# A change to a kernel

A Trainium2 kernel in raw Bass. Each change is traced through the code before it is run; then its result is given, and at the end why.

## The inputs

From the reference program:

~~~python
D_MODEL = 1024
BATCH = 1
SEQ = 512
DEPTH = 2
GRID_W = 64
CTX_LEN = 256
MIX_W = D_MODEL
DA_HEAD_DIM = 64
DA_W = MIX_W // 2
DA_HEADS = DA_W // (2 * DA_HEAD_DIM)
FN_W = MIX_W - DA_W
FN_GROUPS = 4
FN_GW = FN_W // FN_GROUPS
Q_BLOCK = 128
ROPE_THETA = 10000.0
ROPE_AXIS_DIM = DA_HEAD_DIM // 2
HY_FILTER_EMB = 33
HY_FILTER_HIDDEN = 64
HY_DECAY_TARGET = 1e-2
HY_FAST_DECAY = 0.3
HY_SLOW_DECAY = 1.5
FFN_HIDDEN = ((8 * D_MODEL // 3 + 127) // 128) * 128
N_MOD = 6
LN_EPS = 1e-5
F32 = jnp.float32
N_MIXERS = 2
N_HEADS = 8
HEAD_DIM = D_MODEL // N_HEADS
CHUNK = 64
N_GROUPS = 4
EXPERTS_PER_GROUP = 8
N_EXPERTS = N_GROUPS * EXPERTS_PER_GROUP
TOP_K = 2
D_EXPERT = D_MODEL // 2
MOE_BLOCK = 128
EPS = 1e-6
_drawn_inputs = setup_inputs
def setup_inputs(seed=0):
    out = dict(first_inputs(seed))
    for name, value in second_inputs(seed + 1).items():
        if name != "x":
            out[name + "_2"] = value
    return out
def setup_inputs(seed=0):
    import zlib
    import numpy as np
    out = dict(_drawn_inputs(seed))
    spreads = {}
    factors = {'ffn_conv_b': 3.782,
     'da_lam_q2': 2.94,
     'da_subln_g': 8.0,
     'hy_conv_b': 3.182,
     'hy_f_b1': 3.11,
     'hy_f_freq': 4.501,
     'ctx_2': 3.297,
     'c_ctx_2': 4.459,
     'onorm_a_2': 3.862}
    for name, (base, spread) in spreads.items():
        noise = np.random.default_rng([zlib.crc32(name.encode()), seed]).standard_normal(out[name].shape)
        drawn = base * np.exp(spread * noise) if base else spread * noise
        out[name] = jnp.asarray(drawn.astype(out[name].dtype))
    for name, factor in factors.items():
        out[name] = (out[name] * factor).astype(out[name].dtype)
    return out
~~~

## The kernel

This version passes the check below. Parts that the changes do not touch are left out, as marked.

~~~python
import math
from contextlib import ExitStack
import numpy as np
import concourse.bass as bass
from concourse import mybir
F32 = mybir.dt.float32
F32R = mybir.dt.float32r
I32 = mybir.dt.int32
U32 = mybir.dt.uint32
ALU = mybir.AluOpType
ACT = mybir.ActivationFunctionType
AX = mybir.AxisListType
# ... lines 13 to 15 left out
KD = D // P
T = 512
TC = 256
# ... lines 19 to 26 left out
NTC = TC // P
NTA = NT + NTC
KEYS = TC + T
# ... lines 30 to 36 left out
_VECTORS = (
    [(f"mod_b{i}", 48) for i in range(2)]
    + [(f"{n}{i}", 8) for n in ("ln1_g", "ln1_b", "ln2_g", "ln2_b") for i in range(2)]
# ... lines 40 to 56 left out
def _const_layout():
    at = 0
    for name, n in (("ident", P), ("ones", P), ("one_over_d", P), ("one_over_p", P), ("swap", P),
# ... lines 60 to 65 left out
def _constants():
# ... lines 67 to 73 left out
    put("one_over_d", 1.0 / D)
# ... lines 75 to 113 left out
    out = {"const": c, "masks": masks, "rope": rope, "fm_cs": cs, "fm_l": fl, "hy_fwd": fwd, "hy_pair": pair,
           "hy_back": back, "hy_z": z, "hy_decay": decay}
    return {k: np.ascontiguousarray(v, dtype=np.float32) for k, v in out.items()}
class Core:
    def __init__(self, nc, d, stack):
        self.nc, self.d = nc, d
        self.stack = stack
        parts = (("fixed", 0, RING0), ("ring", RING0, W0), ("work", W0, ARENA))
        with ExitStack() as names:
            self.typed = {n: names.enter_context(nc.sbuf_tensor(n + "_rounded", [P, b - a], F32R)) for n, a, b in parts}
        self.areas = [(a, b, stack.enter_context(nc.sbuf_tensor(n, [P, b - a], F32))) for n, a, b in parts]
        self.ps = stack.enter_context(nc.psum_tensor("psum", [P, 8, 512], F32))
        self.kept = {}
        self.stage_end = self.sem("stage_end")
        self.slab_in = [self.sem(f"slab_in{i}") for i in range(SLOTS)]
        self.slab_out = [self.sem(f"slab_out{i}") for i in range(SLOTS)]
        self.slabs = []
        self.arrivals = [0] * SLOTS
        self.norms = self.centred = 0
        self.x = self.view(X0, KD, T)
        self.h = self.view(H0, KD, T)
        self.hc = self.view(HC0, KD, TC)
    def shared(self, name, n):
        if name not in self.kept:
            self.kept[name] = [self.sem(name), 0]
        s, base = self.kept[name]
        self.kept[name][1] += n
        return s, base
# ... lines 142 to 160 left out
    def const(self, name):
        a, n = _CONST_COLS[name]
        return self.columns(CONST0 + a, n)
# ... lines 164 to 172 left out
    def ada(self, layer, what, m):
        a = ADA0 + 64 * layer + 8 * what + m
# ... lines 175 to 198 left out
RING0 = HC0 + KD * TC
# ... lines 200 to 207 left out
    def __init__(self, core):
        self.c = core
# ... lines 210 to 214 left out
class Load(Stage):
    def __init__(self, core):
        super().__init__(core)
        self.loaded, _ = core.shared("loaded", 64)
    def scalar(self, act):
        c, d = self.c, self.c.d
        act.dma_start(c.view(CONST0, NCONST), d["const"]).then_inc(self.loaded, 16)
# ... lines 222 to 231 left out
class ContextFetch:
    def __init__(self, core):
        self.c = core
        self.loaded, self.base = core.shared("loaded", 16)
    def fetch(self, act):
        act.dma_start(self.c.hc, self.c.d["ctx2_t"].rearrange("(k p) t -> p k t", p=P)).then_inc(self.loaded, 16)
    def wait(self, act):
        act.wait_ge(self.loaded, self.base + 16)
class Modulation(Stage):
    def __init__(self, core, layer, w, bias, cond, cond_ctx, acc=None, slabs=(0, 12)):
        super().__init__(core)
        self.layer, self.bias, self.w = layer, bias, w
        self.acc = W0 if acc is None else acc
        self.first, self.slabs = slabs[0], slabs[1] - slabs[0]
        self.jobs = [[(cond, 4 * s)] + ([(cond_ctx, 48 + 4 * s)] if cond_ctx and s < 4 else []) for s in range(*slabs)]
        self.n = []
        if acc is None:
            for s in range(self.slabs):
                self.add_slab()
        self.summed, self.base = core.shared("mod_summed", self.before(self.slabs))
        self.turned, _ = core.shared("mod_turned", self.before(self.slabs))
# ... lines 253 to 257 left out
    def vector_slab(self, dve, s):
# ... lines 259 to 269 left out
        for k in range(1, KD):
            dve.drain()
            for cond, acc in pairs:
                ins = dve.scalar_tensor_tensor(out=acc, in0=w[:, k, :], scalar=c.par(cond, k), in1=acc,
                                               op0=ALU.mult, op1=ALU.add)
                if k == KD - 1:
                    ins.then_inc(self.summed, 1)
        c.used(dve.drain(), self.n[s])
    def tensor_slab(self, pe, s):
        c = self.c
        q = self.before(s)
        for i, (_, col) in enumerate(self.jobs[s]):
            pe.wait_ge(self.summed, self.base + q + i + 1)
            for j in range(4):
                ins = pe.matmul(c.ps[:, 7, col + j:col + j + 1], c.view(self.acc + 512 * ((q + i) % 4) + 128 * j, P),
                                c.const("ones")[:, 0:1], start=True, stop=True)
            ins.then_inc(self.turned, 1)
    def finish(self, dve):
        c = self.c
        dve.wait_ge(self.turned, self.base + self.before(self.slabs))
        out = c.view(ADA0 + 64 * self.layer, 64)
# ... lines 291 to 307 left out
class Gains(Stage):
    def __init__(self, core, layer, gain, what):
        super().__init__(core)
        self.args = layer, gain, what
    def vector(self, dve):
        layer, gain, what = self.args
        v = self.c.view(ADA0 + 64 * layer + 8 * what, 8)
        dve.tensor_tensor(v, v, self.c.pars(gain), ALU.mult)
class Norm(Stage):
    def __init__(self, core, src, dst, tokens, centre, scale, shift, scratch=None, after=None):
        super().__init__(core)
        self.scratch = W0 if scratch is None else scratch
        self.src, self.dst, self.t, self.centre = src, dst, tokens, centre
        self.scale, self.shift = scale, shift
        self.after, self.next = after, None
        self.pe, self.pe0 = core.shared("norm_pe", 2 if centre else 1)
        self.dve, self.dve0 = core.shared("norm_dve", (KD if centre else 0) + 1 + KD)
        self.act, self.act0 = core.shared("norm_act", KD + 1)
        if centre:
            self.mean_done, self.dve_inv = self.pe0 + 1, self.dve0 + KD + 1
        else:
            self.mean_done, self.dve_inv = None, self.dve0 + 1
        self.var_done = self.pe0 + (2 if centre else 1)
        self.tiles, self.tiles0 = core.shared("x_tile", KD)
        self.root = core.view(self.scratch + 512 * KD, tokens)
        self.bank = 1 if centre else 0
        self.behind = 1 if centre else UNITS + 1
    def follow(self, stage, first):
        self.next, self.first = stage, first
    def wait_tile(self, eng, k):
        if self.after:
            eng.wait_ge(self.tiles, self.after.tiles0 + k + 1)
# ... lines 340 to 344 left out
    def mean_tile(self, pe, k):
        self.wait_tile(pe, k)
        ins = pe.matmul(self.c.ps[:, 0, 0:self.t], self.c.const("one_over_d"), self.src[:, k, :],
# ... lines 348 to 350 left out
    def var_tile(self, pe, k):
        pe.wait_ge(self.act, self.act0 + k + 1)
        ins = pe.matmul(self.c.ps[:, self.bank, 0:self.t], self.c.const("one_over_d"),
# ... lines 354 to 356 left out
    def tensor(self, pe):
        c = self.c
        began = self.after is not None and self.after.leads
# ... lines 360 to 387 left out
    def square(self, act, k):
        if not self.centre:
            self.wait_tile(act, k)
        src = self.dst if self.centre else self.src
        act.activation(self.c.view(self.scratch + 512 * k, self.t), src[:, k, :], ACT.Square).then_inc(self.act, 1)
    def scalar(self, act):
# ... lines 394 to 396 left out
        for k in range(KD):
            if self.centre:
                act.wait_ge(self.dve, self.dve0 + k + 1)
                self.square(act, k)
            elif self.after is None or not self.after.leads or k >= KD - UNITS - 1:
                self.square(act, k)
# ... lines 403 to 405 left out
        for k in range(KD):
# ... lines 407 to 412 left out
            ins.then_inc(self.tiles, 1)
            if self.next:
                act.wait_ge(self.tiles, self.tiles0 + k + 1)
# ... lines 416 to 424 left out
        ins = pe.matmul(out, c.rounded(w), c.rounded(x), start=(start and i == 0), stop=(stop and i == 2))
    return ins
class Parts:
    def __init__(self, core, src, src_high, count, units):
        self.c = core
        self.src = [(v[:, k, :], h[:, k, :]) for v, h in zip(src, src_high) for k in range(KD)]
        self.units = units
        self.raised, self.raised0 = core.shared("parts_raised", len(self.src))
        self.cut, self.cut0 = core.shared("parts_cut", len(self.src) + 1)
        self.made, self.made0 = core.shared("parts_high", count)
        self.low, self.low0 = core.shared("parts_low", count - 1)
# ... lines 436 to 450 left out
    def make_high(self, act, u, w, full, done):
        if full:
            act.wait_ge(full, done)
# ... lines 454 to 464 left out
    def first_two(self, pe, outs, ws):
        self.ready(pe, 0)
        self.ready(pe, 1)
        last = []
        for k in range(KD):
            self.ready_source(pe, k)
            x, x_high = self.src[k]
            last = [three(self.c, pe, outs[u], self.unit_high(u)[:, k, :], ws[u][:, k, :], x_high, x,
                          k == 0, k == KD - 1) for u in range(2)]
        return last
# ... lines 475 to 484 left out
class Project(Stage):
    def __init__(self, core, w, src, gate, keep, room):
        super().__init__(core)
        self.gate, self.keep = gate, keep
        self.norm, self.leads, self.route = None, True, None
        self.tiles, self.tiles0 = core.shared("x_tile", KD)
        self.n = [core.slab(k_slab(w, 512 * s, 512 * s + 512)) for s in range(2)]
        self.full, self.base = core.shared("tile_full", KD)
        self.parts = Parts(core, [src], [core.view(room, KD, T)], KD, unit_ring(core, room + KD * T, UNITS))
# ... lines 494 to 505 left out
    def scalar(self, act):
        c = self.c
        if self.route:
            self.route.fetch(act)
# ... lines 510 to 514 left out
        for m in range(UNITS, KD):
# ... lines 516 to 518 left out
            if not self.norm.centre and m > UNITS:
                self.norm.square(act, m - UNITS - 1)
    def vector(self, dve):
# ... lines 522 to 530 left out
        for m in range(KD):
# ... lines 532 to 534 left out
            dve.scalar_tensor_tensor(out=c.x[:, m, :], in0=c.ps[:, m, :], scalar=self.gate(m),
                                     in1=c.x[:, m, :], op0=ALU.mult, op1=ALU.add).then_inc(self.tiles, 1)
# ... lines 537 to 550 left out
class AttentionIn(Stage):
    BESIDE = [2, 5, 8, 12, 14, 17, 19, 20]
    def __init__(self, core, side):
        super().__init__(core)
        self.side = side
        w = core.d["da_w_in"][0]
        self.n = {}
        for s, kind in enumerate("qkfv"):
            at = 512 * "qkvf".index(kind)
            self.n[kind] = core.slab(k_slab(w, at, at + 512))
            for _ in range((1, 2, 2, 3)[s]):
                side.add_slab()
        self.rope_in, self.swapped, self.table = core.sem("rope_in"), core.sem("rope_swapped"), core.sem("rope_table")
        self.tiles = [("q", m) for m in range(4)] + [("k", m) for m in range(4)] + [("kc", m) for m in range(4)]
        self.tiles += [("f", m) for m in range(4)] + [("v", t) for t in range(NTA)]
        self.full, self.base = core.shared("tile_full", len(self.tiles))
        self.free, self.freed = core.shared("tile_used", len(self.tiles))
        self.h_high, self.hc_high = core.view(A_HIGH, KD, T), core.view(A_V + 512 * NTC, KD, TC)
        self.v_high = core.view(A_UNIT, KD, 512)
        self.parts = Parts(core, [core.h, core.hc], [self.h_high, self.hc_high], 16, unit_ring(core, A_UNIT, 4))
# ... lines 571 to 582 left out
    def tensor(self, pe):
        c = self.c
        def swap(r):
            pe.wait_ge(self.rope_in, r + 1)
            pe.matmul(c.ps[:, 4 + r % 2, :], c.const("swap"), c.view(A_RAW + 512 * (r % 2), T),
                      start=True, stop=True).then_inc(self.swapped, 1)
        for i, (kind, m) in enumerate(self.tiles):
# ... lines 590 to 601 left out
            else:
                u = {"q": 0, "k": 4, "kc": 4, "f": 8}[kind] + m
                x_high, x, n = (self.hc_high, c.hc, TC) if kind == "kc" else (self.h_high, c.h, T)
# ... lines 605 to 638 left out
    def vector(self, dve):
# ... lines 640 to 642 left out
        def rotate(r):
            m = r % 4
            dst = c.view(A_Q + T * m, T) if r < 4 else c.view(A_K + KEYS * m + TC, T)
# ... lines 646 to 651 left out
        for i, (kind, m) in enumerate(self.tiles):
# ... lines 653 to 659 left out
            elif kind == "kc":
                dve.tensor_copy(c.view(A_K + KEYS * m, TC), ps[:, 0:TC]).then_inc(self.free, 1)
# ... lines 662 to 672 left out
class Attention(Stage):
    TILES = HEADS * NT
    def __init__(self, core):
        super().__init__(core)
        self.lam_in = core.shared("att_lam_in", 0)[0]
        (self.lam_prod, self.lam_sum, self.lam_exp, self.scores, self.negmax, self.exp,
         self.probs, self.turned, self.copied, self.out, self.kept, self.std, self.scaled, self.opened) = (
            core.sem("att_" + n) for n in ("lam_prod", "lam_sum", "lam_exp", "scores", "negmax",
                "exp", "probs", "turned", "copied", "out", "kept", "std", "scaled", "opened"))
        self.tables = core.sem("fm_table")
        self.lam4 = core.view(A_SMALL, 4)
        self.lamp = core.view(A_SMALL + 4, 2)
        self.lame = core.view(A_SMALL + 6, 2)
        self.lamc = core.view(A_SMALL + 8, 1)
        self.mxs = core.view(A_SMALL + 40, 2, 2)
        self.nms = core.view(A_SMALL + 12, 2, 2)
        self.sms = core.view(A_SMALL + 16, 2, 2)
        self.gain = core.view(A_SMALL + 20, 1)
        self.ms = core.view(A_SMALL + 22, self.TILES)
        self.raw = core.view(A_RAW_OUT, self.TILES, P)
        self.cs = core.view(A_FM, 256)
        self.l = core.view(A_FM + 256, 2, NT, T)
# ... lines 695 to 741 left out
    def tensor(self, pe):
        c = self.c
        pe.wait_ge(self.lam_prod, 1)
        pe.matmul(c.ps[:, 7, 0:2], c.const("ones")[0:64, :], self.lamp[0:64, :], start=True, stop=True)\
# ... lines 746 to 751 left out
        for i in range(self.TILES):
# ... lines 753 to 756 left out
            for kt in range(NTA):
                if kt == 4 and i:
                    pe.wait_ge(self.kept, i)
                ins = pe.transpose(c.ps[:, 6 + kt // 4, P * (kt % 4):P * (kt % 4) + P],
                                   self.e(i, 0)[:, P * kt:P * kt + P], c.const("ident"))
# ... lines 762 to 816 left out
    def turn(self, pe):
        for h in range(HEADS):
            pe.wait_ge(self.scaled, h + 1)
            for t in range(NT):
                ins = pe.transpose(self.c.ps[:, h, P * t:P * t + P], self.raw[:, NT * h + t, :], self.c.const("ident"))
# ... lines 822 to 826 left out
class FourierMix(Stage):
    def __init__(self, core, attention):
        super().__init__(core)
        self.attention = attention
        self.full, self.free, self.done = (core.sem("fm_" + n) for n in ("full", "free", "done"))
        self.cs, self.l = attention.cs, attention.l
        self.ab = core.view(A_K, NT, 4, 256)
    def tensor(self, pe):
# ... lines 835 to 844 left out
        for g in range(4):
# ... lines 846 to 851 left out
            ins.then_inc(self.done, 1)
    def vector(self, dve):
# ... lines 854 to 859 left out
        for g in range(4):
            if g == 2:
                self.attention.finish(dve)
            dve.wait_ge(self.done, g + 1)
# ... lines 864 to 874 left out
class FfnIn(Stage):
    def __init__(self, core, i, side):
# ... lines 877 to 889 left out
        self.tiles = [(s, q) for s in range(NF // 2) for q in range(4)]
# ... lines 891 to 895 left out
    def unit(self, j):
        s, q = self.tiles[j]
# ... lines 898 to 903 left out
    def tensor(self, pe):
        c = self.c
        for j, (s, q) in enumerate(self.tiles):
# ... lines 907 to 920 left out
    def scalar(self, act):
        c, i = self.c, self.i
        def make_high(j, done):
            if j < 2 * NF:
                if j % 4 == 0:
                    c.arrived(act, self.n[j // 4])
                self.parts.make_high(act, j, self.unit(j), self.full if done else None, done)
        make_high(2, 0)
        for j, (s, q) in enumerate(self.tiles):
# ... lines 930 to 944 left out
    def vector(self, dve):
# ... lines 946 to 949 left out
        for j, (s, q) in enumerate(self.tiles):
# ... lines 951 to 967 left out
class FfnOut(Stage):
    def __init__(self, core, i, gate):
        super().__init__(core)
        self.gate, self.leads, self.ahead = gate, False, None
        self.tiles, self.tiles0 = core.shared("x_tile", KD)
        w = core.d["ffn_w_out"][i]
        self.n = [core.slab(row_slab(w, 512 * s, min(512 * s + 512, FFN))) for s in range(6)]
        self.full, self.base = core.shared("tile_full", KD)
        self.cut, self.cut0 = core.shared("parts_cut", NF)
        self.low, self.low0 = core.shared("parts_low", NF)
        self.made, self.made0 = core.shared("parts_high", NF)
        self.free, self.free0 = core.shared("parts_free", NF - 1)
        self.raised, self.raised0 = core.shared("parts_raised", NF)
# ... lines 981 to 1003 left out
    def scalar(self, act):
        c = self.c
        for kt in range(NF):
# ... lines 1007 to 1012 left out
            if kt == 8 and self.ahead:
                self.ahead.fetch(act)
    def vector(self, dve):
# ... lines 1016 to 1023 left out
        for m in range(KD):
            dve.wait_ge(self.full, self.base + m + 1)
            dve.scalar_tensor_tensor(out=c.x[:, m, :], in0=c.ps[:, m, :], scalar=self.gate(m),
                                     in1=c.x[:, m, :], op0=ALU.mult, op1=ALU.add).then_inc(self.tiles, 1)
# ... lines 1028 to 1038 left out
class HyenaFilter(Stage):
    def __init__(self, core):
        super().__init__(core)
        (self.inputs, self.tables, self.lin, self.reduced, self.sine, self.raw, self.windowed,
         self.absolute, self.summed, self.sumdiff, self.spec, self.spec_out) = (
            core.sem("hyf_" + n) for n in ("inputs", "tables", "lin", "reduced", "sine", "raw", "windowed",
                "absolute", "summed", "sumdiff", "spec", "spec_out"))
# ... lines 1046 to 1058 left out
        self.abs, self.total = core.view(HC0, 2, D), core.view(Y_BUF, D)
        core.hy_norm = core.view(ADA0 + 256 - 16, KD)
        self.k = core.view(Y_K, 2, NT, D)
    def fetch(self, act):
        d, s = self.c.d, self.inputs
        act.dma_start(self.z[0:33, :], d["hy_z"]).then_inc(s, 16)
        w4 = d["hy_f_w4"][0].rearrange("p (a b n) -> p a b n", a=2, b=2)
        for b in range(2):
            cols, rows = slice(HID * b, HID * b + HID), slice(HID * b, HID * b + HID)
            act.dma_start(self.w1[0:33, cols], d["hy_f_w1"][0]).then_inc(s, 16)
            act.dma_start(self.w23[0:HID, 0, cols], d["hy_f_w2"][0]).then_inc(s, 16)
            act.dma_start(self.w23[0:HID, 1, cols], d["hy_f_w3"][0]).then_inc(s, 16)
            act.dma_start(self.w4[rows], w4[:, :, b, :]).then_inc(s, 16)
            for i, n in enumerate(("hy_f_b1", "hy_f_b2", "hy_f_b3", "hy_f_freq")):
                act.dma_start(self.vec[rows, i:i + 1], d[n].rearrange("a (p b) -> (a p) b", b=1)).then_inc(s, 16)
    def scalar(self, act):
# ... lines 1075 to 1077 left out
        for layer in range(3):
            act.wait_ge(self.reduced, layer + 1)
            act.activation(self.hid, self.arg, ACT.Sin).then_inc(self.sine, 1)
        for i in range(2 * NT):
# ... lines 1082 to 1084 left out
            if i >= 2:
                act.wait_ge(self.summed, i - 1)
            act.activation(self.abs[:, i % 2, :], src, ACT.Abs).then_inc(self.absolute, 1)
    def vector(self, dve):
# ... lines 1089 to 1092 left out
        for layer in range(3):
            dve.wait_ge(self.lin, layer + 1)
            dve.tensor_scalar(arg, c.ps[:, 0, :], self.vec[:, layer:layer + 1], freq, ALU.add, ALU.mult)
# ... lines 1096 to 1122 left out
        for j in range(8):
# ... lines 1124 to 1134 left out
            if j == 0:
                dve.tensor_copy(self.total, self.abs[:, 0, :]).then_inc(self.summed, 1)
            else:
                dve.tensor_tensor(self.total, self.total, self.abs[:, j % 2, :], ALU.add).then_inc(self.summed, 1)
# ... lines 1139 to 1141 left out
    def tensor(self, pe):
# ... lines 1143 to 1145 left out
        for layer in range(2):
            pe.wait_ge(self.sine, layer + 1)
            pe.matmul(c.ps[:, 0, :], self.w23[0:HID, layer, :], self.hid[0:HID, :], start=True, stop=True)\
# ... lines 1149 to 1172 left out
        pe.wait_ge(self.summed, 2 * NT)
        for m in range(KD):
            ins = pe.matmul(c.ps[:, 7, m:m + 1], self.total[:, P * m:P * m + P], c.const("ones")[:, 0:1],
# ... lines 1176 to 1179 left out
    def __init__(self, core, side):
        super().__init__(core)
        self.side = side
        w = core.d["hy_w_in"][0]
        self.order = [m for part in (1, 2, 0) for m in range(8 * part, 8 * part + 8)]
        self.n = []
        side.add_slab()
        for s in range(6):
            self.n.append(core.slab(k_slab(w, P * self.order[4 * s], P * self.order[4 * s] + 512)))
            side.add_slab()
            if s < 5:
                side.add_slab()
        self.full, self.full0 = core.shared("tile_full", 24)
        self.centre, self.centre0 = core.shared("tile_centre", 24)
        self.conv, self.conv0 = core.shared("tile_used", 24)
        self.parts = Parts(core, [core.h], [core.view(Y_TAB, KD, T)], 24, unit_ring(core, HC0, 2))
# ... lines 1196 to 1256 left out
class HyenaConv(Stage):
    def __init__(self, core):
        super().__init__(core)
        (self.table, self.turned, self.turned_out, self.spec, self.prod, self.y, self.y_out) = (
            core.sem("hyc_" + n) for n in ("table", "turned", "turned_out", "spec", "prod", "y", "y_out"))
        self.v, self.x0 = core.view(Y_HB, KD, T), core.view(Y_HF, KD, T)
        self.vt = core.view(Y_VT, NT, D)
        self.tab = core.view(Y_TAB, 2, NT, T)
        self.k = core.view(Y_K, 2, NT, D)
        self.back = core.view(HC0, 2, 2, T)
        self.made = core.view(Y_BUF, 4, T)
        core.mix = self.x0
# ... lines 1269 to 1271 left out
    def tensor(self, pe):
        c = self.c
        for i in range(8):
# ... lines 1275 to 1277 left out
            for m in range(4):
                ins = pe.transpose(c.ps[:, i % 4, P * m:P * m + P], self.v[:, 4 * half + m, P * t:P * t + P],
                                   c.const("ident"))
# ... lines 1281 to 1353 left out
    def __init__(self, core):
        super().__init__(core)
        w = core.d["w_in_b_2"][0]
        self.order = [m for part in (1, 2, 0) for m in range(8 * part, 8 * part + 8)]
        self.n = [core.slab(k_slab(w, P * self.order[4 * s], P * self.order[4 * s] + 512)) for s in range(6)]
        self.full, self.full0 = core.shared("tile_full", 24)
        self.free, self.free0 = core.shared("tile_used", 24)
        self.parts = Parts(core, [core.h], [core.view(B_END, KD, T)], 24, unit_ring(core, B_END + KD * T, UNITS))
# ... lines 1362 to 1445 left out
class DeltaGates:
    def __init__(self, core):
        self.c = core
        self.n = core.slab(k_slab(core.d["w_in_a_2"][0], 4 * D, 4 * D + 32))
        (self.rows, self.full, self.sigmoid, self.shifted, self.soft, self.gate, self.turned) = (
            core.sem("gate_" + n) for n in ("rows", "full", "sigmoid", "shifted", "soft", "gate", "turned"))
        self.rowed, self.rowed0 = core.shared("route_rowed", 1)
        v = core.view
        self.g, self.beta, self.gcum = v(G_G, NTA, 16), v(G_BETA, NTA, 16), v(G_GC, NTA, 16)
        self.t1, self.t2 = v(G_T1, NTA, 16), v(G_T2, NTA, 16)
        self.alog, self.dt = v(G_ROW, 16), v(G_ROW + 16, 16)
        self.kept = v(G_LANE + LANE, KEYS)
        self.ba = core.ps[:, 2, 0:32 * NTA].rearrange("p (t n) -> p t n", n=32)
    def fetch(self, act):
        c, d = self.c, self.c.d
        act.dma_start(self.alog, d["a_log_a_2"].rearrange("a b c -> (a b c)").partition_broadcast(P)).then_inc(self.rows, 16)
        act.dma_start(self.dt, d["dt_bias_a_2"].rearrange("a b c -> (a b c)").partition_broadcast(P)).then_inc(self.rows, 16)
        act.dma_start(c.view(G_MASK, 14 * P), d["masks"]).then_inc(self.rows, 16)
    def tile(self, pe, k, ctx):
        c = self.c
        src, bank, n = (c.hc, 1, TC) if ctx else (c.h, 0, T)
# ... lines 1467 to 1470 left out
        dve.tensor_copy(self.kept[0:32, :], self.c.pair(0, KEYS)[0:32, :]).then_inc(self.rowed, 1)
    def turn(self, pe):
        c = self.c
        pe.wait_ge(self.rowed, self.rowed0 + 1)
        for t in range(NTA):
            at = T + P * t if t < NTC else P * (t - NTC)
            ins = pe.transpose(c.ps[:, 2, 32 * t:32 * t + 32], self.kept[0:32, at:at + P], c.const("ident")[0:32, 0:32])
        ins.then_inc(self.turned, 1)
    def row(self, v):
        return v.unsqueeze(1).to_broadcast([P, NTA, 16])
    def shift(self, dve):
        dve.wait_ge(self.rows, 48)
        dve.wait_ge(self.turned, 1)
        dve.tensor_tensor(self.t1, self.ba[:, :, 16:32], self.row(self.dt), ALU.add).then_inc(self.shifted, 1)
    def rates(self, act):
        act.wait_ge(self.rows, 48)
        act.activation(self.alog, self.alog, ACT.Exp)
        act.wait_ge(self.shifted, 1)
        act.activation(self.t2, self.t1, ACT.Abs)
        act.drain()
        act.activation(self.t2, self.t2, ACT.Exp, scale=-1.0)
        act.drain()
        act.activation(self.t2, self.t2, ACT.Ln, bias=self.c.eps(2)).then_inc(self.soft, 1)
        act.activation(self.beta, self.ba[:, :, 0:16], ACT.Sigmoid).then_inc(self.sigmoid, 1)
    def decay(self, dve):
        dve.wait_ge(self.soft, 1)
        dve.scalar_tensor_tensor(out=self.t1, in0=self.t1, scalar=0.0, in1=self.t2, op0=ALU.max, op1=ALU.add)
        dve.drain()
        dve.tensor_tensor(self.t1, self.t1, self.row(self.alog), ALU.mult)
        dve.drain()
        dve.tensor_scalar(self.g, self.t1, -1.0, None, ALU.mult).then_inc(self.gate, 1)
    def sum(self, pe):
        pe.wait_ge(self.gate, 1)
        pe.matmul(self.c.ps[:, 3, 0:96], self.c.const("cum_f"), self.c.view(G_G, 96), start=True, stop=True)
        pe.matmul(self.c.ps[:, 3, 96:192], self.c.const("cum_b"), self.c.view(G_G, 96), start=True, stop=True)\
            .then_inc(self.turned, 1)
    def keep_sums(self, dve):
        dve.wait_ge(self.sigmoid, 1)
        dve.wait_ge(self.turned, 2)
        for b in range(2):
# ... lines 1511 to 1522 stand in the diff
        return self.c.view(G_LANE + (512 * KD + 256 * k if ctx else 512 * k), TC if ctx else T)
# ... lines 1524 to 1534 stand in the diff
            self.gates.tile(pe, k, False)
        self.heads.project(pe, 0, 0, range(KD))
        for k in range(KD):
            pe.wait_ge(self.tiles, self.tiles0 + KD + k + 1)
            self.gates.tile(pe, k, True)
# ... lines 1540 to 1551 stand in the diff
        act.activation(self.root_c, c.ps[:, 3, 0:TC], ACT.Sqrt, bias=c.eps(1)).then_inc(self.squared, 1)
# ... lines 1553 to 1566 stand in the diff
            act.wait_ge(self.tiles, self.tiles0 + KD + k + 1)
            heads.lift(act, k, True)
    def vector(self, dve):
        c, heads, full = self.c, self.heads, self.gates.full
        def normed(i, root, src, dst):
            dve.wait_ge(self.squared, self.squared0 + 2 * KD + i + 1)
            dve.reciprocal(root, root)
            dve.drain().then_inc(self.normed, 1)
            for k in range(KD + 2):
                if k < KD:
                    dve.tensor_tensor(dst[:, k, :], src[:, k, :], root, ALU.mult).then_inc(self.normed, 1)
# ... lines 1578 to 1583 stand in the diff
class DeltaHeads(Stage):
    PER = {"slab": 64, "full": 6, "centre": 5, "conv": 5, "silu": 5, "square": 3, "sumsq": 4,
           "std": 2, "root": 2, "unit": 2, "turned": 2, "turned_out": 2, "cols": 2, "rows": 2, "grown": 2, "tt": 2, "eg": 1,
           "flat": 2, "kk": 3, "qk": 1, "m1": 2, "side": 1, "mt": 10, "a": 12, "a_out": 24, "x": 12, "upd": 13,
           "z": 12, "r": 12, "vn": 12, "vn_out": 13, "vnd": 12, "su": 12, "s": 13, "o": 1,
           "end": 3}
    def __init__(self, core, gates):
        super().__init__(core)
        self.gates = gates
        self.s = {n: core.sem("dn_" + n) for n in self.PER}
        v = core.view
        self.z, self.q, self.k, self.v = v(G_Z, T), v(G_Q, T), v(G_K, KEYS), v(G_V, KEYS)
        self.kt, self.vt = v(G_KT, NTA, P), v(G_VT, NTA, P)
        self.g, self.beta, self.gcum, self.kd, self.gl = (v(G_COL + 12 * i, 2, NTA) for i in range(5))
        self.eg, self.bg = v(G_EG, 2, NTA), v(G_EG + 12, 2, NTA)
        self.kz = v(G_VT, KEYS)
        self.settled = core.shared("expert_settled", 0)[0]
        self.order = [[0, 1, 2, 3, 4, 5], [1, 0, 5, 4, 3, 2]]
        self.o = v(G_O, T)
        self.taps = v(G_TAPS, 3, 3)
        self.z_now = v(G_MIX + KD * T, T)
        self.root = v(G_MIX + KD * T + T, 14)
        core.mix = v(G_MIX, KD, T)
        self.before = len(core.slabs)
        slots = [RING0 + SLOT * ((self.before + i) % SLOTS) for i in range(SLOTS)]
        self.slab_high = v(slots[1], 4, KD, P)
        self.src = {False: (v(slots[2], KD, T), core.h, T), True: (v(slots[3] + KD * TC, KD, TC), core.hc, TC)}
        self.raised, self.raised0 = core.shared("parts_raised", 2 * KD)
        self.cut, self.cut0 = core.shared("parts_cut", 2 * KD)
        self.made, self.made0 = core.shared("parts_high", 4 * DHEADS)
        self.low, self.low0 = core.shared("parts_low", 4 * DHEADS)
    def weight_high(self, act, h, part):
        self.wait(act, h, "slab", 64)
        high(self.c, act, self.slab_high[:, part], self.slab_dst()[:, part]).then_inc(self.made, 1)
    def lift(self, act, k, ctx):
        x_high, x, _ = self.src[ctx]
        high(self.c, act, x_high[:, k, :], x[:, k, :]).then_inc(self.raised, 1)
    def lower(self, dve, k, ctx):
        x_high, x, _ = self.src[ctx]
        dve.wait_ge(self.raised, self.raised0 + (KD if ctx else 0) + k + 1)
        low(self.c, dve, x[:, k, :], x_high[:, k, :]).then_inc(self.cut, 1)
# ... lines 1625 to 1635 left out
    def pool_head(self, pool, h):
        s = self.s
        def scores(l):
# ... lines 1639 to 1641 left out
            pool.tensor_tensor(qk, qk, self.lane(l, L_M, KEYS)[:, TC:KEYS], ALU.mult)
        def grown(l):
            last = P - 1 if l == 0 else 0
            g = self.lane(l, L_KBG, KEYS)
            self.wait(pool, h, "grown", l + 1)
            pool.tensor_tensor(self.lane(l, L_QD, T), self.q, g[:, TC:KEYS], ALU.mult)
            pool.tensor_copy(self.gl[:, l, :], g.rearrange("p (t n) -> p t n", n=P)[:, :, last])
# ... lines 1649 to 1678 left out
    def wait_mixed(self, eng, h, name, n):
        first = {"cols": 1, "square": 2, "sumsq": 2, "std": 1, "root": 1}[name]
# ... lines 1681 to 1702 left out
    def tensor(self, pe):
        self.project(pe, 0, 1, range(KD))
        self.gates.turn(pe)
        for i in range(2, 5):
            self.project(pe, 0, i, range(KD))
        self.gates.sum(pe)
# ... lines 1709 to 1715 left out
    def vector(self, dve):
        self.load_taps(dve, 0)
        self.convolve(dve, 0, 0)
        self.gates.shift(dve)
        for i in range(1, 3):
            self.convolve(dve, 0, i)
        self.gates.decay(dve)
        for i in range(3, 5):
            self.convolve(dve, 0, i)
        self.gates.keep_sums(dve)
# ... lines 1726 to 1730 left out
    def scalar(self, act):
        for i in range(3):
            self.evacuate(act, 0, i)
        self.gates.rates(act)
# ... lines 1735 to 1758 left out
    def lengths(self, pe, h, squares, roots):
        c, ident = self.c, self.c.const("ident")
        self.wait(pe, h, "conv", 5)
        for i, (at, n) in enumerate(((0, NTA), (NTA, NT))):
            pe.wait_ge(self.s["square"], squares + i + 1)
            for t in range(n):
                ins = pe.matmul(c.ps[:, 6, at + t:at + t + 1], self.lane(i, L_L, n, P)[:, t, :],
                                c.const("ones")[:, 0:1], start=True, stop=True)
# ... lines 1767 to 1773 left out
    def turn_values(self, pe, h):
        self.wait(pe, h, "conv", 5)
        self.wait(pe, h, "silu", 5)
        for t in range(NTA):
            ins = pe.transpose(self.c.pair(4, KEYS)[:, P * t:P * t + P], self.v[:, P * t:P * t + P], self.c.const("ident"))
        ins.then_inc(self.s["turned"], 1)
    def turn_keys(self, pe, h):
        self.wait(pe, h, "unit", 2)
        for t in range(NTA):
            ins = pe.transpose(self.c.pair(6, KEYS)[:, P * t:P * t + P], self.k[:, P * t:P * t + P], self.c.const("ident"))
# ... lines 1784 to 1790 left out
    def evacuate(self, act, h, i):
# ... lines 1792 to 1796 left out
        if i < 5:
            act.activation(self.dest(i), c.ps[:, 4 + i % 4, 0:TC if ctx else T], ACT.Copy, scale=self.col(1, part))\
# ... lines 1799 to 1804 left out
    def convolve(self, dve, h, i):
        part, ctx = self.TILES[i]
        self.wait(dve, h, "centre", i + 1)
        conv3(dve, self.dest(i), self.c.ps[:, 4 + i % 4, :], self.col(0, part), self.col(2, part), TC if ctx else T)\
# ... lines 1809 to 1814 left out
    def squares(self, act, h):
        act.drain()
        for i, v in enumerate((self.k, self.q)):
            act.activation(self.lane(i, L_L, (KEYS, T)[i]), v, ACT.Square).then_inc(self.s["square"], 1)
# ... lines 1819 to 1833 left out
    def tensor_head(self, pe, h, more):
        c, s = self.c, self.s
        ident = c.const("ident")
        def decays(l):
            for t in range(NTA):
                ins = pe.matmul(c.pair(4 * l, KEYS)[:, P * t:P * t + P], self.g[:, l, t:t + 1].to_broadcast([P, P]),
                                c.const(("cum_f", "cum_b")[l]), start=True, stop=True)
# ... lines 1841 to 1938 left out
        self.wait_mixed(pe, h, "square", 3 if more else 1)
        for t in range(NT):
            ins = pe.matmul(c.ps[:, 0, t:t + 1], self.lane(0, L_T, NT, P)[:, t, :], c.const("one_over_p")[:, 0:1],
# ... lines 1942 to 1951 left out
    def dest(self, i):
        return (self.q, self.k[:, 0:TC], self.k[:, TC:KEYS], self.v[:, 0:TC], self.v[:, TC:KEYS])[i]
    def col(self, tap, part):
        return self.taps[:, tap, part:part + 1]
    def scalar_head(self, act, h, more):
# ... lines 1957 to 2007 left out
        act.activation(self.lane(0, L_T, T), self.o, ACT.Square).then_inc(s["square"], 1)
# ... lines 2009 to 2012 left out
    def vector_head(self, dve, h, more):
# ... lines 2014 to 2020 left out
        for l in range(2):
            tri = c.const(("cum_f", "cum_b")[l]).unsqueeze(1).to_broadcast([P, NT, P])
# ... lines 2023 to 2026 left out
        ident = c.const("ident").unsqueeze(1).to_broadcast([P, NTA, P])
# ... lines 2028 to 2030 left out
        def decayed(l):
            last = P - 1 if l == 0 else 0
            self.wait(dve, h, "flat", l + 1)
            dve.tensor_copy(self.kd[:, l, :], self.lane(l, L_M, NTA, P)[:, :, last])
# ... lines 2035 to 2134 left out
class Route(Stage):
# ... lines 2136 to 2169 left out
    def fetch(self, act):
        d = self.c.d
        act.dma_start(self.rw[:, :, 0:GROUPS], d["router_g_2"][self.i].rearrange("(k p) n -> p k n", p=P)).then_inc(self.w, 16)
        act.dma_start(self.rw[:, :, GROUPS:36], d["router_e_2"][self.i].rearrange("(k p) n -> p k n", p=P)).then_inc(self.w, 16)
# ... lines 2174 to 2215 left out
    def tensor(self, pe):
        c = self.c
        pe.wait_ge(self.w, self.base["w"] + 32)
        for k in range(KD):
            pe.wait_ge(self.norm.tiles, self.norm.tiles0 + k + 1)
# ... lines 2221 to 2223 left out
        for t in range(NT):
            ins = pe.transpose(c.ps[:, 7, 36 * t:36 * t + 36], self.lg_rows[0:36, P * t:P * t + P],
                               c.const("ident")[0:36, 0:36])
        ins.then_inc(self.logits, 1)
        for i in range(8):
# ... lines 2229 to 2231 left out
            for m in range(4):
                ins = pe.transpose(c.ps[:, i % 4, P * m:P * m + P], c.h[:, 4 * half + m, P * t:P * t + P], c.const("ident"))
            ins.then_inc(self.turned, 1)
        pe.wait_ge(self.hot_done, self.base["hot_done"] + 1)
        pe.matmul(c.ps[:, 5, 0:32 * (NT + 1)], c.const("ones"), self.sums.rearrange("p t e -> p (t e)"),
                  start=True, stop=False, skip_group_check=True)
        ins = pe.matmul(c.ps[:, 5, 0:32 * NT], c.const("before"), self.both.rearrange("p t e -> p (t e)"),
                        start=False, stop=True, skip_group_check=True)
        ins.then_inc(self.rank, 1)
    def vector(self, dve):
        c, new = self.c, self.new
        iota = c.const("iota")
# ... lines 2244 to 2324 left out
        dve.tensor_tensor_scan(ends, c.const("ones")[:, 0:EXPERTS], nb, 0.0, ALU.mult, ALU.add)
# ... lines 2326 to 2344 left out
class Experts(Stage):
# ... lines 2346 to 2388 left out
    def sync(self, sp):
        sp.wait_ge(self.route.planned, self.route.base["planned"] + 1)
        first, more = self.steps(sp)
        def load(step, i, o, j, fresh=False, after=None):
# ... lines 2393 to 2396 left out
            if after:
                sp.wait_ge(after, 16 * i + 16)
# ... lines 2399 to 2477 left out
    def tensor(self, pe):
        c = self.c
        ident = c.const("ident")
# ... lines 2481 to 2668 left out
class Combine(Stage):
    def __init__(self, core, i, gate):
        super().__init__(core)
        self.i, self.gate, self.leads = i, gate, False
        self.tiles, self.tiles0 = core.shared("x_tile", KD)
        self.rows, self.rows0 = core.shared("combine_rows", 16 * NT)
        self.sum, self.sum0 = core.shared("combine_sum", NT)
        self.turned, self.turned0 = core.shared("combine_turned", KD)
        self.y = core.view(W0, NT, 2, D)
# ... lines 2678 to 2681 left out
    def vector(self, dve):
# ... lines 2683 to 2690 left out
        for m in range(KD):
            dve.wait_ge(self.turned, self.turned0 + m + 1)
            dve.scalar_tensor_tensor(out=c.x[:, m, :], in0=c.ps[:, m, :], scalar=self.gate(m), in1=c.x[:, m, :],
                                     op0=ALU.mult, op1=ALU.add).then_inc(self.tiles, 1)
    def tensor(self, pe):
        c = self.c
        pe.wait_ge(self.sum, self.sum0 + NT)
        for m in range(KD):
            for t in range(NT):
                ins = pe.transpose(c.ps[:, m, P * t:P * t + P], self.y[:, t, 0, P * m:P * m + P], c.const("ident"))
            ins.then_inc(self.turned, 1)
class Store(Stage):
    def __init__(self, core):
        super().__init__(core)
        self.stored, self.base = core.shared("loaded", 16)
    def scalar(self, act):
        act.dma_start(self.c.d["out"].rearrange("(k p) t -> p k t", p=P), self.c.h).then_inc(self.stored, 16)
        act.wait_ge(self.stored, self.base + 16)
def stages(core):
    c, d = core, core.d
    out = []
    def add(s, joined=False):
        s.joined, s.index = joined, len(out)
        s.number = sum(not q.joined for q in out)
        out.append(s)
        return s
    def g(layer, what):
        return lambda m: c.ada(layer, what, m)
    def p(name):
        return lambda m: c.par(name, m)
    add(Load(c))
    for i in range(2):
        if i == 0:
            add(Modulation(c, 0, d["mod_w"][0], "mod_b0", "c", "c_ctx", slabs=(0, 4)))
            add(Loaded(c))
        if i == 1:
            add(ffn.ahead)
        before = add(Norm(c, c.x, c.h, T, True, g(i, 1), g(i, 0), scratch=Y_HF if i else W0), joined=True)
        if i == 0:
            context = add(Norm(c, c.hc, c.hc, TC, True, g(0, 7), g(0, 6)), joined=True)
            mixer = add(AttentionIn(c, Modulation(c, 0, d["mod_w"][0], "mod_b0", "c", None, acc=A_P, slabs=(4, 12))))
            context.follow(mixer, False)
            attention = add(Attention(c), joined=True)
            add(FourierMix(c, attention))
            mix, w = c.view(A_MIX, KD, T), d["da_w_out"][0]
        else:
            mixer = add(HyenaIn(c, Modulation(c, 3, d["ada_w_2"][1], "ada_b1", "c_2", None, acc=Y_ACC)))
            add(HyenaConv(c))
            mix, w = c.mix, d["hy_w_out"][0]
        before.follow(mixer, True)
        project = add(Project(c, w, mix, g(i, 2), ALPHA, room=W0), joined=True)
        norm = project.norm = add(Norm(c, c.x, c.x, T, True, p(f"ln1_g{i}"), p(f"ln1_b{i}"), after=project), joined=True)
        norm = add(Norm(c, c.x, c.h, T, True, g(i, 4), g(i, 3), after=norm), joined=True)
        if i == 0:
            side = Modulation(c, 1, d["mod_w"][1], "mod_b1", "c", None, acc=F_ACC)
        else:
            side = Modulation(c, 2, d["ada_w_2"][0], "ada_b0", "c_2", "c_ctx_2", acc=F_ACC)
        ffn = add(FfnIn(c, i, side))
# ... lines 2749 to 2755 stand in the diff
            add(Gains(c, l, f"norm_mix{i}", 1), joined=True)
            add(Gains(c, l, f"norm_ffn{i}", 4), joined=True)
# ... lines 2758 to 2764 stand in the diff
            add(Gains(c, l, f"norm_mix{i}", 1), joined=True)
            add(Gains(c, l, f"norm_ffn{i}", 4), joined=True)
            norm = add(Norm(c, c.x, c.h, T, False, g(l, 1), g(l, 0), scratch=B_END + 7 * D, after=combine), joined=True)
            mixer = add(ShortConv(c))
            norm.follow(mixer, True)
            mix, w = c.view(B_Y, KD, T), d["w_out_b_2"][0]
        room = B_END if i else W0
        project = add(Project(c, w, mix, g(l, 2), 1.0, room=room), joined=True)
        project.norm = add(Norm(c, c.x, c.h, T, False, g(l, 4), g(l, 3), scratch=room + 7 * D, after=project), joined=True)
        route = project.route = Route(c, i, project.norm)
        add(route)
        ex = Experts(c, i, ("w1_2", "w3_2", "w2_2"), route)
        ex.at = len(c.slabs)
        add(ex)
        combine = add(Combine(c, i, g(l, 5)), joined=True)
    add(Norm(c, c.x, c.h, T, False, p("final_norm"), None, scratch=B_END + 7 * D, after=combine))
    add(Store(c))
    return out
def build(nc, d):
    with ExitStack() as stack:
        core = Core(nc, d, stack)
        plan = stages(core)
        block = stack.enter_context(nc.Block())
        def meet(eng, s):
            if not s.joined:
                eng.drain().then_inc(core.stage_end, 1)
                eng.wait_ge(core.stage_end, 4 * (s.number + 1))
        @block.sync
        def _(sp):
            n = 0
            for s in plan:
                if isinstance(s, DeltaHeads):
                    while n < s.before:
                        core.load_slab(sp, n)
                        n += 1
                    s.sync(sp)
                if isinstance(s, Experts):
                    while n < s.at:
                        core.load_slab(sp, n)
                        n += 1
                    s.sync(sp)
# ... lines 2806 to 2835 left out
def layout(inputs):
    a = {k: np.asarray(v) for k, v in inputs.items()}
    vec = {}
    for i in range(2):
        vec[f"mod_b{i}"], vec[f"ada_b{i}"] = a["mod_b"][i], a["ada_b_2"][i]
        for n in ("ln1_g", "ln1_b", "ln2_g", "ln2_b"):
# ... lines 2842 to 2877 left out
~~~

## The check

Each version is built for the chip and then run in the instruction-level simulator with its race detector on. The run must end, and the outputs must be finite and agree with the reference within bounds. A version can fail by a data race, a semaphore race, a deadlock, NaN or inf, wrong values, a read of memory that it has not written, or a refusal by the build. The simulator fills memory that was never written with NaN and refuses most reads of bytes that still belong to an earlier tile.

## Change 1, to the kernel above

~~~diff
--- before.py
+++ after.py
@@ -1511,12 +1511,13 @@
             dve.tensor_copy(self.gcum[:, :, 8 * b:8 * b + 8],
                             self.c.ps[:, 3, 96 * b:96 * b + 96].rearrange("p (t n) -> p t n", n=16)[:, :, 8 * b:8 * b + 8])
 class DeltaIn(Stage):
-    def __init__(self, core, layer, context, gates, heads):
+    def __init__(self, core, layer, context, gates, heads, after):
         super().__init__(core)
+        self.after = after
         self.layer, self.context, self.gates, self.heads = layer, context, gates, heads
         self.summed, self.summed0 = core.shared("norm_pe", 2)
         self.squared, self.squared0 = core.shared("norm_act", 2 * KD + 2)
-        self.normed, self.normed0 = core.shared("norm_dve", 2 * KD + 2)
+        self.normed, self.normed0 = core.shared("norm_dve", 2 * KD + 4)
         self.tiles, self.tiles0 = core.shared("x_tile", 2 * KD)
         self.root_x, self.root_c = core.view(G_LANE + 768 * KD, T), core.view(G_LANE + 768 * KD + T, TC)
     def square(self, k, ctx):
@@ -1524,11 +1525,9 @@
     def tensor(self, pe):
         c = self.c
         for i in range(2):
-            for k in range(KD):
-                pe.wait_ge(self.squared, self.squared0 + KD * i + k + 1)
-                ins = pe.matmul(c.ps[:, 2 + i, 0:(T, TC)[i]], c.const("one_over_d"), self.square(k, i == 1),
-                                start=(k == 0), stop=(k == KD - 1))
-            ins.then_inc(self.summed, 1)
+            pe.wait_ge(self.normed, self.normed0 + i + 1)
+            pe.matmul(c.ps[:, 2 + i, 0:(T, TC)[i]], c.const("one_over_d"), self.square(0, i == 1), start=True, stop=True)\
+                .then_inc(self.summed, 1)
         c.arrived(pe, self.gates.n)
         for k in range(KD):
             pe.wait_ge(self.tiles, self.tiles0 + k + 1)
@@ -1540,12 +1539,13 @@
         c.used(pe.drain(), self.gates.n)
     def scalar(self, act):
         c, heads = self.c, self.heads
-        self.gates.fetch(act)
         for k in range(KD):
+            act.wait_ge(self.tiles, self.after.tiles0 + k + 1)
             act.activation(self.square(k, False), c.x[:, k, :], ACT.Square).then_inc(self.squared, 1)
         self.context.wait(act)
         for k in range(KD):
             act.activation(self.square(k, True), c.hc[:, k, :], ACT.Square).then_inc(self.squared, 1)
+        self.gates.fetch(act)
         act.wait_ge(self.summed, self.summed0 + 1)
         act.activation(self.root_x, c.ps[:, 2, :], ACT.Sqrt, bias=c.eps(1)).then_inc(self.squared, 1)
         act.wait_ge(self.summed, self.summed0 + 2)
@@ -1553,14 +1553,14 @@
         for part in range(4):
             heads.weight_high(act, 0, part)
         for k in range(KD):
-            act.wait_ge(self.normed, self.normed0 + k + 2)
+            act.wait_ge(self.normed, self.normed0 + k + 4)
             v = c.h[:, k, :]
             act.activation(v, v, ACT.Identity, scale=c.ada(self.layer, 1, k), bias=c.ada(self.layer, 0, k))\
                 .then_inc(self.tiles, 1)
             act.wait_ge(self.tiles, self.tiles0 + k + 1)
             heads.lift(act, k, False)
         for k in range(KD):
-            act.wait_ge(self.normed, self.normed0 + KD + k + 3)
+            act.wait_ge(self.normed, self.normed0 + KD + k + 5)
             v = c.hc[:, k, :]
             act.activation(v, v, ACT.Identity, scale=c.ada(self.layer, 7, k), bias=c.ada(self.layer, 6, k))\
                 .then_inc(self.tiles, 1)
@@ -1578,6 +1578,14 @@
                 if k >= 2:
                     dve.wait_ge(full, KD * i + k - 1)
                     heads.lower(dve, k - 2, i == 1)
+        for i in range(2):
+            total = self.square(0, i == 1)
+            dve.wait_ge(self.squared, self.squared0 + KD * i + 1)
+            for k in range(1, KD):
+                dve.wait_ge(self.squared, self.squared0 + KD * i + k + 1)
+                dve.tensor_tensor(total, total, self.square(k, i == 1), ALU.add)
+                done = dve.drain()
+            done.then_inc(self.normed, 1)
         normed(0, self.root_x, c.x, c.h)
         normed(1, self.root_c, c.hc, c.hc)
         self.gates.keep_rows(dve)
@@ -2749,7 +2757,7 @@
         norm.follow(ffn, True)
         ffn = add(FfnOut(c, i, g(i, 5)), joined=True)
         ffn.ahead = HyenaFilter(c) if i == 0 else ContextFetch(c)
-        add(Norm(c, c.x, c.x, T, True, p(f"ln2_g{i}"), p(f"ln2_b{i}"), after=ffn), joined=(i == 0))
+        last = add(Norm(c, c.x, c.x, T, True, p(f"ln2_g{i}"), p(f"ln2_b{i}"), after=ffn), joined=True)
     for i in range(2):
         l = 2 + i
         if i == 0:
@@ -2758,7 +2766,7 @@
             add(Gains(c, l, "norm_mix0", 7), joined=True)
             gates = DeltaGates(c)
             heads = DeltaHeads(c, gates)
-            add(DeltaIn(c, l, ffn.ahead, gates, heads), joined=True)
+            add(DeltaIn(c, l, ffn.ahead, gates, heads, last), joined=True)
             add(heads)
             mix, w = c.mix, d["w_out_a_2"][0]
         else:
~~~

### Trace

1. The hunks in order.
- `DeltaIn.__init__`: new `after`; `norm_dve` reservation goes from 2·KD+2 to 2·KD+4 (18 to 20, KD=8).
- `tensor`: two 8-matmul groups into banks 2 and 3 become one matmul each, gated by `normed`.
- `scalar`: `gates.fetch` moves behind the sixteen squares; each x square waits for `x_tile`.
- `scalar`, later: `normed` waits move from +k+2 to +k+4, and from +KD+k+3 to +KD+k+5.
- `vector`: DVE sums the squares in place in `square(0, ctx)`.
- `stages`: the last LayerNorm becomes `joined=True` and is passed to `DeltaIn`.

2. Do the `normed` values agree? DVE increments once for the x total (1) and once for the context total (2). Then `normed(0,...)` gives its drain (3) and eight tiles (4 to 11). `normed(1,...)` gives its drain (12) and tiles (13 to 20). ACT waits for k+4: 4 at k=0, 7 at k=3, 11 at k=7. Context waits are KD+k+5: 13, 16 at k=3, 20. PE waits for 1 and 2. The total of 20 equals 2·8+4, so the next `norm_dve` user starts at the right base.

3. Do the `squared` values agree? ACT makes 8 x squares (1 to 8), 8 context squares (9 to 16), then the roots (17, 18). For i=0, DVE waits for 1, then k+1: 2 at k=1, 5 at k=4, 8 at k=7. For i=1 it waits for 9, then 10 to 16. Root waits are 2·KD+i+1 = 17 and 18. All are met by exactly the intended writer.

4. Is the in-place sum safe? `dve.tensor_tensor(total, total, self.square(k, i == 1), ALU.add)` reads what the preceding add wrote. The Trainium skill warns that a same-engine read-after-write is not protected by the automatic flush. Here `done = dve.drain()` is an explicit drain after every add, and the last one carries `then_inc(self.normed, 1)`. Both inputs have the same partitions, F32 and SBUF, so the operation is legal. Shapes are [128,512] and [128,256]. There is no quadrant mismatch.

5. Is the arithmetic the same? A matmul with `one_over_d` (1/1024) over partitions is linear, so summing the eight squares first gives the same mean square up to rounding. `start=True, stop=True` sets one whole group. Output is 512 or 256 fp32 columns, within one bank.

6. Does any cycle of waits appear? ACT makes all sixteen squares, then fetches, then waits `summed0 + 1`. PE needs `normed` 1, and DVE needs `squared` 8. Nothing before these needs the roots. The second total needs `squared` 16, which ACT has issued before its `summed` wait. The context wait is fed by `ContextFetch.fetch`, issued at `kt == 8` in `FfnOut` on ACT, earlier. No cycle.

7. How strong was the barrier that is removed? `meet` acts only when `not s.joined`; where the loop calls it is left out. The name `stage_end` and the grouping of the plan fit a meeting after the stage. So LayerNorm, Gains, `DeltaIn` and the heads now run on without the meeting. `number` is computed in `add`, so later counts shift together, and `4 * (s.number + 1)` still matches.

8. Can ACT square an x tile too early? `act.wait_ge(self.tiles, self.after.tiles0 + k + 1)` uses the same `x_tile` semaphore, at the LayerNorm's own base. ACT wrote those tiles with `ins.then_inc(self.tiles, 1)`, all eight issued before `DeltaIn`. The semaphore holds only earlier counts from ordered stages: `FfnOut`'s eight DVE increments precede the LayerNorm's. No foreign increment can satisfy the wait.

9. May the squares at `G_LANE` land on the LayerNorm's scratch at `W0`? The addresses are not printed, so overlap is assumed. Readers of that scratch are PE (variance) and DVE (root). The reserved counts give DVE KD scaled tiles after the inverse, and ACT's eight final activations consume them; the waits themselves stand in lines left out. If each takes the matching DVE count, as the numbering `dve_inv` suggests, ACT is past every DVE read of the root, and the root lies behind all variance matmuls. FfnOut's PE operands are older still.

10. Do the DMAs of `gates.fetch` need the old barrier? They write `G_ROW` and `G_MASK`, possibly old FFN or scratch bytes. A DMA is not ordered by ACT's stream against running ACT instructions. It now follows the k=7 wait on `x_tile`, whose increment marks completion of the LayerNorm's last ACT write, and the context squares. The new squares were concurrent with this DMA before, hence they sit on other bytes. `rows` is still waited at 48 by `shift` and `rates`, which run in the heads.

11. PSUM. FfnOut's results occupy banks 0 to 7, read by DVE in `in0=c.ps[:, m, :]`. PE writes bank 2 only after `normed` 1, a drained DVE point later than all those reads. LayerNorm uses banks 0 and 1. `gates.tile` writes bank 0 only after `DeltaIn`'s x tile 1 and bank 1 later, when ACT and DVE have left them. PE writing bank 3 during ACT's read of bank 2 touches another bank. No collision.

12. Gains. DVE multiplies `ADA0` columns whose writer, `Modulation.finish`, lies in FfnIn before its own meeting. The three calls touch separate eight-column groups. ACT reads `c.ada(self.layer, 1, k)` after `normed` 4, behind DVE drains. `c.h` is written by DVE now without the barrier; its old readers were FfnIn's, before that stage's meeting.

13. Roots: `root_x` starts at `G_LANE + 768 * KD`. Context squares end at 512·KD+256·KD, exactly there. Writing `root_x` while DVE still sums context squares is disjoint.

14. Ring slots. `weight_high` and `lift` write `slots[1]` to `slots[3]` from ACT, after `summed` 2, hence after all FfnOut use. What SP and Pool do first in the heads is left out. Pool previously met everyone after the LayerNorm and now may enter its head code during FfnOut. The printed Pool piece waits first (`self.wait(pool, h, "grown", l + 1)`). The guard of SP's first head load is not printed and remains the open point.

15. Weighing: all changed counts match, the sum is drained, and, Gains apart (step 12), every access freed from the barrier on ACT, DVE and PE is tied to LayerNorm completion. The riskiest new access is ACT's square and the DMA after it over old work bytes, closed by `act.wait_ge(self.tiles, self.after.tiles0 + k + 1)`. A remaining doubt is a race from SP or Pool starting early in unseen lines. The forecast is a pass.

Verdict before the run: it passes the check (chance of passing: 75 in 100).

### Result

The version passed the check. It also gave the right result on a Trainium2 chip.

## Why change 1 passed

A near version failed with a data race:

~~~text
RaceCondition: Single-core race (core 0)
READ(fixed) without proper synchronization with prior op WRITE(fixed) which is Activation instruction #733, but this READ is only synchronized with Activation instructions through #732.
Prior Instruction I-12692 : ACT Activation wait:S[norm_dve]>=146 out=[dt.float32@fixed_set+2238:[[12478, 128], [1, 512]]] in=[dt.float32@fixed_set+2238:[[12478, 128], [1, 512]], dt.float32@fixed_set+1252:[[12478, 128], [1, 1]], dt.float32@fixed_set+1236:[[12478, 128], [1, 1]], 0] func=ActivationFunctionType.Identity  update:S[x_tile]++1
[cut]
~~~

From that version to this one:

~~~diff
--- before.py
+++ after.py
@@ -1512,6 +1512,7 @@
                             self.c.ps[:, 3, 96 * b:96 * b + 96].rearrange("p (t n) -> p t n", n=16)[:, :, 8 * b:8 * b + 8])
 class DeltaIn(Stage):
-    def __init__(self, core, layer, context, gates, heads):
+    def __init__(self, core, layer, context, gates, heads, after):
         super().__init__(core)
+        self.after = after
         self.layer, self.context, self.gates, self.heads = layer, context, gates, heads
         self.summed, self.summed0 = core.shared("norm_pe", 2)
@@ -1540,4 +1541,5 @@
         c, heads = self.c, self.heads
         for k in range(KD):
+            act.wait_ge(self.tiles, self.after.tiles0 + k + 1)
             act.activation(self.square(k, False), c.x[:, k, :], ACT.Square).then_inc(self.squared, 1)
         self.context.wait(act)
@@ -2756,5 +2758,5 @@
         ffn = add(FfnOut(c, i, g(i, 5)), joined=True)
         ffn.ahead = HyenaFilter(c) if i == 0 else ContextFetch(c)
-        add(Norm(c, c.x, c.x, T, True, p(f"ln2_g{i}"), p(f"ln2_b{i}"), after=ffn), joined=True)
+        last = add(Norm(c, c.x, c.x, T, True, p(f"ln2_g{i}"), p(f"ln2_b{i}"), after=ffn), joined=True)
     for i in range(2):
         l = 2 + i
@@ -2765,5 +2767,5 @@
             gates = DeltaGates(c)
             heads = DeltaHeads(c, gates)
-            add(DeltaIn(c, l, ffn.ahead, gates, heads), joined=True)
+            add(DeltaIn(c, l, ffn.ahead, gates, heads, last), joined=True)
             add(heads)
             mix, w = c.mix, d["w_out_a_2"][0]
~~~

The most fragile place is the first square of each x tile in `DeltaIn.scalar`. The last LayerNorm writes `c.x` on ACT, and with `joined=True` the `stage_end` meeting no longer separates that from `act.activation(self.square(k, False), c.x[:, k, :], ACT.Square)` on the same engine. The protecting line is `act.wait_ge(self.tiles, self.after.tiles0 + k + 1)`: it waits for the increment that the write of tile k itself made.

The near version lacked this wait. Its message names the earlier write, an ACT Identity on `fixed` updating `x_tile`, and a READ synchronised "through #732" while the write is #733. The reader is not named. It is likely that square, because adding the wait is the only difference that orders anything; the other lines only carry `last` to it. The write's own wait, on `norm_dve`, covers only work before the write, not the write itself. In the earlier passing kernel the stage was not joined for i=1, so `eng.drain().then_inc(core.stage_end, 1)` and its wait protected the read.

With that square as the reader, the deciding rule is that program order on ACT or DVE is not synchronisation with a prior write by the same engine; the message itself does not name the reader's engine. The Trainium skill agrees, as it measures stale same-engine reads after writes without a semaphore. The new DVE sum holds by the same rule: `done = dve.drain()` follows every add, and `normed` counts 1 and 2 gate PE.

The trace in hindsight. The forecast was right. Step 8 decided it: the wait uses the LayerNorm's own base, and FfnOut's increments precede it. Recounted: 20 `normed` increments, `squared` 1 to 18, and ACT waits 4 to 11 and 13 to 20 all agree. Step 9 guessed the LayerNorm's unprinted waits and the overlap of `G_LANE` with its scratch, step 10 inferred separate bytes from earlier concurrency, and step 14 rested on unseen SP and Pool code. The pass, and the correct chip result, show no fault from an early SP or Pool start. They do not show which left-out lines guard it.

To carry over. When a stage meeting is removed, look for reads that follow a write on the same engine, and check that each is covered by a wait that proves that write complete (here on the count that exactly that write increments, with that stage's own base) or by an explicit drain.
